# A change to a kernel

A Trainium2 kernel in Tile. Each change is traced through the code before it is run; then its result is given, and at the end why.

## The inputs

From the reference program:

~~~python
D_MODEL = 1024
BATCH = 1
SEQ = 256
DEPTH = 2
N_GROUPS = 4
GROUP_WIDTH = D_MODEL // N_GROUPS
MIX_WIDTH = N_GROUPS * GROUP_WIDTH
HEAD_DIM = 64
GROUP_HEADS = GROUP_WIDTH // HEAD_DIM
N_IN_SLICES = 10
ROPE_THETA = 10000.0
MOBA_BLOCK = 256
MOBA_TOPK = 3
MOBA_QCHUNK = 16
DILATED_CONFIGS = ((128, 1), (512, 4), (2048, 16))
GMLP_CHUNK = 128
GMLP_GROUPS = 4
CONV_WIDTH = 31
D_FF_DENSE = 2816
N_EXPERTS = 8
TOP_K = 2
D_FF_EXPERT = 3584
MOE_ROW_BLOCK = 256
N_DENSE_LAYERS = (DEPTH + 1) // 2
N_MOE_LAYERS = DEPTH // 2
NORM_EPS = 1e-6
NEG_INF = -1e30
ATTN_SCALE = HEAD_DIM ** -0.5
kernel_name = 'hybrid_moba_dilated_gmlp_conformer_moe_block'
~~~

The reference program's inputs, by name, type and shape:

~~~text
x: float32 [1, 256, 1024]
c: float32 [1, 1024]
positions: int32 [1, 256]
ada_w: float32 [2, 1024, 6144]
ada_b: float32 [2, 6144]
mix_pre_g: float32 [2, 1024]
mix_post_g: float32 [2, 1024]
ffn_pre_g: float32 [2, 1024]
ffn_post_g: float32 [2, 1024]
w_in: float32 [2, 1024, 2560]
w_out: float32 [2, 1024, 1024]
group_out_g: float32 [2, 4, 256]
gmlp_ws: float32 [2, 4, 128, 128]
gmlp_b: float32 [2, 4, 128]
conv_w: float32 [2, 31, 256]
conv_b: float32 [2, 256]
conv_ln_g: float32 [2, 256]
conv_ln_b: float32 [2, 256]
ffn_w_gate: float32 [1, 1024, 2816]
ffn_w_up: float32 [1, 1024, 2816]
ffn_w_down: float32 [1, 2816, 1024]
router_w: float32 [1, 1024, 8]
router_b: float32 [1, 8]
moe_w_gate: float32 [1, 8, 1024, 3584]
moe_w_up: float32 [1, 8, 1024, 3584]
moe_w_down: float32 [1, 8, 3584, 1024]
~~~

## The kernel

This version passes the check below. Parts that the changes do not touch are left out, as marked.

~~~python
import math
from contextlib import ExitStack, contextmanager
from functools import partial
import numpy as _np
import concourse.bass as bass
import concourse.tile as tile
from concourse import mybir
from concourse._compat import with_exitstack
F = mybir.dt.float32
FR = mybir.dt.float32r
I32 = mybir.dt.int32
AF = mybir.ActivationFunctionType
OP = mybir.AluOpType
P = 128
D = 1024
S = 256
KC = D // P
NL = 2
EPS = 1e-6
HD = 64
NE = 8
FF = 2816
FE = 3584
CW = 31
# ... lines 25 to 45 stand in the diff
               ("mix_post", NL * KC), ("ffn_post", NL * KC), ("group_g", NL * KC),
               ("conv_w", NL * 2 * CW), ("conv_b", NL * 2), ("gmlp_b", NL * 4), ("router", KC * NE),
               ("freq", 32)):
    VEC[_n] = (_o, _w)
    _o += _w
NV = _o
CON, CON2 = {}, {}
for _c, _l in ((CON, (("ident", P), ("ones", P), ("upper", P), ("iota", P), ("lower", NE * NE))),
# ... lines 54 to 59 left out
NCON, NCON2 = CON.pop(None), CON2.pop(None)
# ... lines 61 to 69 left out
def kernel_body(ctx: ExitStack, tc: tile.TileContext, a: dict):
    nc = tc.nc
    V, A, G, T, SY = nc.vector, nc.scalar, nc.gpsimd, nc.tensor, nc.sync
    const = ctx.enter_context(tc.tile_pool(name="const", bufs=1))
    rawp = ctx.enter_context(tc.tile_pool(name="rawp", bufs=RAW))
    hip = ctx.enter_context(tc.tile_pool(name="hip", bufs=HL))
    lop = ctx.enter_context(tc.tile_pool(name="lop", bufs=HL))
    small = ctx.enter_context(tc.tile_pool(name="small", bufs=3))
    mmp = ctx.enter_context(tc.tile_pool(name="mmp", bufs=4, space=bass.MemoryType.PSUM))
    trp = ctx.enter_context(tc.tile_pool(name="trp", bufs=2, space=bass.MemoryType.PSUM))
    accp = ctx.enter_context(tc.tile_pool(name="accp", bufs=2, space=bass.MemoryType.PSUM))
    gatep = ctx.enter_context(tc.tile_pool(name="gatep", bufs=1))
    sqp = ctx.enter_context(tc.tile_pool(name="sqp", bufs=1))
    hTp = ctx.enter_context(tc.tile_pool(name="hTp", bufs=1))
    early = ExitStack()
    pre = early.enter_context(tc.tile_pool(name="pre", bufs=1))
    rawp1 = early.enter_context(tc.tile_pool(name="rawp1", bufs=RAW1))
    con = const.tile([P, NCON], F, name="con")
# ... lines 88 to 90 left out
    rbias = const.tile([P, NE], F, name="rbias")
    posi = const.tile([P, 2], I32, name="posi")
    x = const.tile([P, 2, D], F, name="x")
    gw = pre.tile([P, NL, 4, P], F, name="gw")
    half_ = const.tile([P, 4], F, name="half")
# ... lines 96 to 99 left out
    def vc(n, i, w=KC):
        o = VEC[n][0] + i
        return vec[:, o:o + w]
    ident, ones = cn("ident"), cn("ones")
    def mm_t(name):
        return mmp.tile([P, 512], F, name=name, tag="mm")
    def tr_t(name):
# ... lines 107 to 124 stand in the diff
        low() if later is None else later.append(low)
        return hi, lo
    def split(src):
        raw = load(src)
        return [part(raw, i) for i in range(2)]
    region = ExitStack()
    def order(engines):
        region.close()
        region.enter_context(tc.manual_schedule(engines=engines))
    done = []
    @contextmanager
    def behind():
        with ExitStack() as s:
            for ins in done:
                s.enter_context(tc.issue_after(ins.ins))
            yield
    units = []
    ahead = {"half": 0, "raw": None, "parts": {}, "taken": 0}
    def half(later=None):
        u, i = divmod(ahead["half"], 2)
        if u < len(units):
            if i == 0:
                ahead["raw"] = load(units[u])
            ahead["parts"].setdefault(u, []).append(part(ahead["raw"], i, later))
            ahead["half"] += 1
    def take():
        u = ahead["taken"]
        ahead["taken"] += 1
        return ahead["parts"].pop(u)
    def mms(todo):
        for ps, xh, xl, w, off, n, first, last in todo:
            hi, o = w[off // HU][0], off % HU
            T.matmul(ps, fr(xh), fr(hi[:, o:o + n]), start=first, stop=False)
            T.matmul(ps, fr(xl), fr(hi[:, o:o + n]), start=False, stop=False)
        for ps, xh, xl, w, off, n, first, last in todo:
            lo, o = w[off // HU][1], off % HU
            T.matmul(ps, fr(xh), fr(lo[:, o:o + n]), start=False, stop=last)
# ... lines 162 to 169 left out
    def meansq(dst, src, n, of):
        junk = sqp.tile([P, n], F, name="junk", tag="junk")
        return A.activation(junk, src, AF.Square, scale=of ** -0.5, accum_out=dst)
    sil = pre.tile([P, KC], F, name="sil")
    sil32 = pre.tile([P, KC, 32], F, name="sil32")
    sc = pre.tile([P, 2, 2, 32], F, name="sc")
    mod = const.tile([P, NL, 6, KC], F, name="mod")
    def silu_c():
        V.tensor_scalar(sil, vc("c", 0), 0.5, None, op0=OP.mult)
        th = small.tile([P, KC], F, name="cth", bufs=1)
        A.activation(th, sil, AF.Tanh)
        V.scalar_tensor_tensor(sil, th, 1.0, sil, op0=OP.add, op1=OP.mult)
        V.tensor_copy(sil32, sil[:, :, None].to_broadcast([P, KC, 32]))
    def angles():
        with tc.tile_pool(name="ang", bufs=1) as angp:
# ... lines 185 to 187 left out
            for b in range(2):
                V.tensor_scalar(ang[:, b, :], vc("freq", 0, 32), posf[:, b:b + 1], None, op0=OP.mult)
# ... lines 190 to 193 left out
            for i, ph in enumerate((0.25, 0.0)):
# ... lines 195 to 199 left out
                V.scalar_tensor_tensor(r, k, -C1, ang, op0=OP.mult, op1=OP.add)
                V.scalar_tensor_tensor(r, k, -C2, r, op0=OP.mult, op1=OP.add)
                V.scalar_tensor_tensor(r, k, -C3, r, op0=OP.mult, op1=OP.add)
                if i == 0:
# ... lines 204 to 217 stand in the diff
                raw = load(a["ada_w"][l, s, u])
                for j in range(2):
                    k = 2 * u + j
                    junk = spare["pool"].tile([P, D], F, name="ajunk", tag="ajunk", bufs=1)
                    V.tensor_tensor_reduce(junk, raw[:, j * D:(j + 1) * D], spare["sil"], 1.0, 0.0, OP.mult, OP.add,
                                           accum_out=mod[:, l, s, k:k + 1])
# ... lines 224 to 230 stand in the diff
            for j in range(2):
                for n in range(2):
                    o = 32 * (2 * j + n)
                    T.matmul(ps[o:o + 32, :], sil32[:, 2 * u + j, :], raw[:, j * D + n * 512:j * D + (n + 1) * 512],
                             start=u == 0, stop=u == 3, tile_position=(0, o))
            yield
        acc = sqp.tile([P, D], F, name="arow", tag="k4", bufs=2)
        A.copy(acc[:, :512], ps)
        yield
        tp = tr_t("aps2")
        for k in range(4):
            T.transpose(tp[:, k, :], acc[:, k * P:(k + 1) * P], ident)
# ... lines 243 to 249 stand in the diff
            ps = tr_t("gps")
            for k in range(4):
                dg = small.tile([P, P], F, name="diag", tag="diag")
                V.tensor_scalar(dg, ident, cols[:, 4 * n + k:4 * n + k + 1], None, op0=OP.mult)
                T.matmul(ps[:, k, :], ones, dg, start=True, stop=True)
            A.copy(g[:, n * 512:(n + 1) * 512], ps.rearrange("p a b -> p (a b)"))
    def gate_rows(l, s):
        g = gatep.tile([P, D], F, name="gate", tag="gate")
        in_rows(g, mod[:, l, s, :])
        return g
    def prenorm(l, f):
        hT = [hTp.tile([P, KC, S], F, name=f"hT{i}", tag=f"hT{i}") for i in range(2)]
        xn = {}
        def scale(b):
            st = small.tile([P, 4], F, name="pst", tag="pst")
            for n in range(2):
                sq = meansq(st[:, n:n + 1], x[:, b, n * 512:(n + 1) * 512], 512, D)
            rsqrt(st[:, 2:3], st[:, 0:1], 1, st[:, 1:2], EPS)
            xn[b] = sqp.tile([P, D], F, name="xn", tag="k4", bufs=2)
            for g in range(2):
                sl = slice(g * 512, (g + 1) * 512)
                ins = V.tensor_scalar(xn[b][:, sl], x[:, b, sl], st[:, 2:3], None, op0=OP.mult)
            return ins, sq
        def turn(b):
            hf = sqp.tile([P, KC, P], F, name="hfl", tag="k4", bufs=2)
            for g in range(2):
# ... lines 276 to 287 left out
                A.copy(fr(hT[0][sl]), fl)
                V.tensor_sub(fr(hT[1][sl]), fl, hT[0][sl])
        return hT, scale, turn
    def firstnorm(l, f, pool):
        hT, scale, _ = prenorm(l, f)
        xT = pool.tile([P, KC, S], F, name="xT0")
        def before():
            for b in range(2):
                st = small.tile([P, 4], F, name="pst", tag="pst")
                for n in range(2):
                    meansq(st[:, n:n + 1], x[:, b, n * 512:(n + 1) * 512], 512, D)
                rsqrt(st[:, 2:3], st[:, 0:1], 1, st[:, 1:2], EPS)
                xn = sqp.tile([P, D], F, name="xn", tag="k4", bufs=2)
                for g in range(2):
                    sl = slice(g * 512, (g + 1) * 512)
                    V.tensor_scalar(xn[:, sl], x[:, b, sl], st[:, 2:3], None, op0=OP.mult)
                for g in range(2):
# ... lines 305 to 307 left out
                    V.tensor_copy(xT[:, 4 * g:4 * g + 4, b * P:(b + 1) * P], ps)
        def after():
            for g in range(4):
                fl = sqp.tile([P, 2, S], F, name="fl", tag="k4", bufs=2)
# ... lines 312 to 322 left out
    def postnorm(b, y, g, out=None, beside=lambda: None):
        st = small.tile([P, 4], F, name="qst", tag="qst")
        tt = sqp.tile([P, D], F, name="pnt", tag="k4", bufs=2)
        for n in range(2):
            meansq(st[:, n:n + 1], y[n], 512, D)
            sl = slice((1 - n) * 512, (2 - n) * 512)
            V.tensor_mul(tt[:, sl], y[1 - n], g[:, sl])
        rsqrt(st[:, 2:3], st[:, 0:1], 1, st[:, 1:2], EPS)
        beside()
        for n in range(2):
            sl = slice(n * 512, (n + 1) * 512)
            V.scalar_tensor_tensor(x[:, b, sl], tt[:, sl], st[:, 2:3], x[:, b, sl], op0=OP.mult, op1=OP.add)
            if out is not None:
                SY.dma_start(out[:, sl], x[:, b, sl])
    def finish(scale, turn, fill, last, y, g):
# ... lines 338 to 344 left out
        for fn in fill[:F1]:
# ... lines 346 to 351 left out
        def rest():
# ... lines 353 to 355 left out
    def mixer(l, hT, pending, close, spare):
        with ExitStack() as s:
# ... lines 358 to 401 left out
            def taps():
                cg = [mp.tile([P, S], F, name=f"cg{h}") for h in range(2)]
                for t in range(CW):
                    for h in range(2):
# ... lines 406 to 408 left out
                        src = xp[:, h, t:t + S]
# ... lines 410 to 425 left out
            def cout_a(b):
# ... lines 427 to 430 left out
                st, mv, rs = at["cst"], at["cmv"], at["crs"]
# ... lines 432 to 485 left out
            def gmlp_a(b):
# ... lines 487 to 491 left out
                st, mv, rs, gel = at["gst"], at["gmv"], at["grs"], at["gel"]
# ... lines 493 to 515 left out
            def group_a(g, b):
                st = small.tile([P, 2], F, name="mst", tag="mst")
# ... lines 518 to 536 left out
            acc = {}
# ... lines 538 to 548 left out
            gt = {}
# ... lines 550 to 600 left out
            def last(b):
# ... lines 602 to 608 left out
    def dense(l, hT, pending, close, spare):
        with ExitStack() as s:
            fp = s.enter_context(tc.tile_pool(name="ffn", bufs=1))
            f2 = spare["pool"] = s.enter_context(tc.tile_pool(name="ffn2", bufs=2))
            aT = [fp.tile([P, FF // P, S], F, name=f"aT{i}") for i in range(2)]
            ps, res = {}, {}
            later = {}
            pos = {"j": 0}
            spare["sil"] = fp.tile([P, D], F, name="silr")
# ... lines 618 to 645 left out
            def silu(i, n, b, p):
                res[i, b] = f2.tile([P, 512], F, name="g_", tag="g_", bufs=4)
                A.activation(res[i, b][:, :n], p[:, :n], AF.Silu)
            def times(i, n, b, p):
                V.tensor_mul(res[i, b][:, :n], res[i, b][:, :n], p[:, :n])
            def turned(i, n, b):
# ... lines 652 to 655 left out
                A.copy(fr(aT[0][sl]), tp[:, :n // P, :])
                V.tensor_sub(fr(aT[1][sl]), tp[:, :n // P, :], aT[0][sl])
            for i in range(6):
                n = 512 if i < 5 else 256
                for m in range(2):
                    if i == m == 0:
# ... lines 662 to 664 left out
                        w.append(take())
                        slot()
                        gu(i, n, m, 1, 0, w[1])
                        pending()
# ... lines 669 to 677 left out
            acc = [[acc_t("dn") for _ in range(2)], [mm_t("dn2") for _ in range(2)]]
            nu = FF // S
            def dn(u, b, w):
                for j in range(2):
                    k = 2 * u + j
                    sl = (slice(None), k, slice(b * P, (b + 1) * P))
                    mms([(acc[b][n], aT[0][sl], aT[1][sl], w, j * D + n * 512, 512, k == 0, k == FF // P - 1)
# ... lines 685 to 691 left out
            def last(b):
# ... lines 693 to 696 left out
            return close(last, lambda b: acc[b], lambda: spare["gate"])
    lg = const.tile([P, 2, NE], F, name="lg")
    rx = const.tile([P, 2], F, name="rx")
    above = const.tile([P, 2, NE], F, name="above")
    sel = const.tile([P, 2, NE], F, name="sel")
    rank = const.tile([P, 2, NE], F, name="rank")
    wr = const.tile([P, KC, NE], F, name="wr")
    psr = {}
    def router(l):
        ws = pre.tile([P, KC, NE], F, name="ws")
        cs = pre.tile([P, NE], F, name="cs")
        w = vc("router", 0, KC * NE).rearrange("p (k e) -> p k e", k=KC)
        V.tensor_tensor(wr, w, mod[:, l, 4, :, None].to_broadcast([P, KC, NE]), op=OP.mult)
        V.tensor_tensor(ws, w, mod[:, l, 3, :, None].to_broadcast([P, KC, NE]), op=OP.mult)
        V.tensor_reduce(cs, ws.rearrange("p k e -> p e k"), axis=mybir.AxisListType.X, op=OP.add)
# ... lines 712 to 718 stand in the diff
        for g in range(2):
            for k in range(4):
                T.transpose(ps[g][:, k, :], x[:, b, (4 * g + k) * P:(4 * g + k + 1) * P], ident)
        sq = [lambda g=g: meansq(st[:, g:g + 1], x[:, b, g * 512:(g + 1) * 512], 512, D) for g in range(2)]
        sq[0]()
        beside()
        for g in range(2):
            (V.tensor_copy if g else A.copy)(psr["xt"][:, 4 * g:4 * g + 4, b * P:(b + 1) * P], ps[g])
        sq[1]()
        rsqrt(rx[:, b:b + 1], st[:, 0:1], 1, st[:, 1:2], EPS)
    def logits(b):
        if b == 0:
            psr["lg"] = acc_t("logits")
        p = psr["lg"][:, b * NE:(b + 1) * NE]
        for k in range(KC):
            T.matmul(p, psr["xt"][:, k, b * P:(b + 1) * P], wr[:, k, :], start=k == 0, stop=k == KC - 1)
        psr[b] = p
    def choose(b):
        V.scalar_tensor_tensor(lg[:, b, :], psr[b], rx[:, b:b + 1], rbias, op0=OP.mult, op1=OP.add)
        bc = [P, NE, NE]
        g2 = small.tile([P, 2, NE, NE], F, name="ge", tag="diag")
        ge, gt_ = g2[:, 0], g2[:, 1]
        l0, l1 = lg[:, b, None, :].to_broadcast(bc), lg[:, b, :, None].to_broadcast(bc)
        V.tensor_tensor(ge, l0, l1, op=OP.is_ge)
        V.tensor_tensor(gt_, l0, l1, op=OP.is_gt)
        V.tensor_tensor(ge, ge, cn("lower").rearrange("p (e f) -> p e f", e=NE), op=OP.mult)
        V.tensor_tensor(ge, ge, gt_, op=OP.max)
        V.tensor_reduce(above[:, b], ge, axis=mybir.AxisListType.X, op=OP.add)
        V.tensor_scalar(sel[:, b], above[:, b], 1.5, None, op0=OP.is_lt)
        if b == 0:
            psr["rank"] = acc_t("rank")
            T.matmul(psr["rank"][:, :NE], cn("upper"), sel[:, 0], start=True, stop=True)
            T.matmul(psr["rank"][:, NE:2 * NE], ones, sel[:, 0], start=True, stop=False)
        else:
# ... lines 753 to 777 stand in the diff
            y = ep.tile([P, 2, D], F, name="y")
            def halves(b, n):
                sl = slice(n * 512, (n + 1) * 512)
                A.activation(fr(ht[0][:, b, sl]), x[:, b, sl], AF.Copy, scale=rx[:, b:b + 1])
                return lambda: V.scalar_tensor_tensor(fr(ht[1][:, b, sl]), x[:, b, sl], rx[:, b:b + 1], ht[0][:, b, sl],
                                                      op0=OP.mult, op1=OP.subtract)
            rp = s.enter_context(tc.tile_pool(name="route", bufs=1))
            m = rp.tile([P, 2], F, name="m")
            def weights():
                sf = sel.rearrange("p b e -> p (b e)")
                cps = tr_t("counts").rearrange("p a b -> p (a b)")
                T.matmul(cps[:, :2 * NE], ones, sf, start=True, stop=True)
                V.tensor_reduce(m, lg, axis=mybir.AxisListType.X, op=OP.max)
                V.tensor_tensor(gat, lg, m[:, :, None].to_broadcast([P, 2, NE]), op=OP.subtract)
                A.activation(gat, gat, AF.Exp)
                V.tensor_mul(gat, gat, sel)
                V.tensor_reduce(m, gat, axis=mybir.AxisListType.X, op=OP.add)
                V.reciprocal(m, m)
                V.tensor_tensor(gat, gat, m[:, :, None].to_broadcast([P, 2, NE]), op=OP.mult)
                V.tensor_copy(above.rearrange("p b e -> p (b e)"), cps[:, :2 * NE])
# ... lines 798 to 808 stand in the diff
                        fn()
                    if i + AHEAD < len(steps):
                        w[i + AHEAD] = take() if ahead["parts"] else split(steps[i + AHEAD][0])
                    if i < 0:
                        continue
                    _, use, follow = steps[i]
                    use(w.pop(i))
                    for delay, fn in follow:
                        if delay:
                            later.setdefault(i + delay, []).append(fn)
                        else:
                            fn()
# ... lines 821 to 831 stand in the diff
                        V.tensor_scalar(io, cn("iota"), float(base), None, op0=OP.add)
                    else:
                        io = cn("iota")
                    V.tensor_scalar(fr(oh[:, b, :]), io, rank[:, b, e:e + 1], sel[:, b, e:e + 1],
                                    op0=OP.is_equal, op1=OP.mult)
                def gather(tp, q, b, ks=range(4), js=range(2)):
                    for k in ks:
                        kk = 4 * q + k
                        for i in js:
                            T.matmul(tp[:, k, :], fr(ht[i][:, b, kk * P:(kk + 1) * P]), fr(oh[:, b, :]),
                                     start=k == i == b == 0, stop=k == 3 and i == b == 1)
                def modulate(tp, q, engine):
                    fl = sqp.tile([P, 4, P], F, name="fl", tag="k4", bufs=2)
                    for k in range(4):
                        sc_, sh_ = mod[:, l, 4, 4 * q + k:4 * q + k + 1], mod[:, l, 3, 4 * q + k:4 * q + k + 1]
                        if engine is V:
# ... lines 848 to 851 left out
                def parts(fl, q):
                    h_ = xe[:, 0, 4 * q:4 * q + 4, :]
                    A.copy(fr(h_), fl)
                    V.tensor_sub(fr(xe[:, 1, 4 * q:4 * q + 4, :]), fl, h_)
                def part(q):
# ... lines 857 to 859 left out
                    parts(modulate(tp, q, A), q)
                def route():
                    tp = [mm_t("xTp").rearrange("p (a b) -> p a b", a=4) for _ in range(2)]
# ... lines 863 to 865 left out
                    lo = [halves(b, n) for b in range(2) for n in range(2)]
                    half(low)
                    half(low)
                    lo[0]()
                    lo[1]()
# ... lines 871 to 873 left out
                    lo[2]()
                    ranks(1)
                    onehot(1)
                    lo[3]()
# ... lines 878 to 881 left out
                    parts(fl[0], 0)
                    parts(fl[1], 1)
                    low[1]()
                    for _ in range(3):
                        half()
                def back():
                    tp = tr_t("ohp")
                    for b in range(2):
                        T.transpose(tp[:, b, :], oh[:, b, :], ident)
                    for b in range(2):
                        T.matmul(tp[:, 2, :1], oh[:, b, :], gat[:, b, e:e + 1], start=b == 0, stop=b == 1)
                    A.copy(fr(ohT), tp[:, :2, :])
                    V.tensor_copy(gs, tp[:, 2, :1])
                return (xe, ohT, gs), [lambda: (onehot(0), onehot(1)), lambda: part(0), lambda: part(1), back, route]
            def scatter(acc, ohT, gs, end, fresh):
                eo = [sqp.tile([P, 2, 512], F, name=f"eo{j}", tag="k4", bufs=2) for j in range(2)]
                def weigh():
                    for n in range(2):
                        A.activation(fr(eo[0][:, n, :]), acc[n], AF.Copy, scale=gs)
                        V.scalar_tensor_tensor(fr(eo[1][:, n, :]), acc[n], gs, eo[0][:, n, :], op0=OP.mult,
                                               op1=OP.subtract)
                def add(b):
                    for n in range(2):
                        sp = end[b][n] if end else tr_t("scp").rearrange("p a b -> p (a b)")
                        for j in range(2):
                            T.matmul(sp, fr(ohT[:, b, :]), fr(eo[j][:, n, :]), start=j == 0 and not end, stop=j == 1)
                        yy = y[:, b, n * 512:(n + 1) * 512]
                        if fresh:
                            A.copy(yy, sp)
# ... lines 911 to 918 stand in the diff
                    steps.append((src, use, list(follow)))
                def start(e):
                    st["disp"][e], todo = dispatch(e, base)
                    return todo
                def up(e, i, m, u, h):
                    def use(w):
                        xe = st["disp"][e][0]
                        if u == 0:
                            h[m] = mm_t("egu")
                        for j in (0, 2):
                            mms([(h[m], xe[:, 0, 4 * u + jj, :], xe[:, 1, 4 * u + jj, :], w, jj * 512, 512,
# ... lines 930 to 936 stand in the diff
                def turn(h):
# ... lines 938 to 944 stand in the diff
                    V.tensor_sub(fr(h["aT"][1]), h["tp"], h["aT"][0])
                def down(e, i, u, h):
                    def use(w):
                        if i == u == 0:
                            st["acc"][e] = [acc_t("eacc") for _ in range(2)]
                        aT = h["aT"]
                        for j in range(2):
                            k = 4 * i + 2 * u + j
                            mms([(st["acc"][e][n], aT[0][:, 2 * u + j, :], aT[1][:, 2 * u + j, :], w, j * D + n * 512,
# ... lines 954 to 963 stand in the diff
                        e, i = tiles[n]
                        h = hs[n] = {}
                        for m in range(2):
                            for u in range(2):
                                follow = []
                                if u == 1:
# ... lines 970 to 984 stand in the diff
                                d = {}
# ... lines 986 to 1015 stand in the diff
                    for n in range(2):
# ... lines 1017 to 1034 stand in the diff
    units += [a["ffn_dn"][u] for u in range(FF // S)]
    units += [a["w_in"][1, n, u] for n in range(5) for u in range(2)] + [a["w_out"][1, g] for g in outs]
    units += [a["moe_gu"][m, 0, u] for m, u in ((0, 0), (0, 1), (1, 0))]
    def step(g):
        return lambda: next(g, None)
    def chain(*gs):
        for g in gs:
            yield from g
    order(MAN)
    SY.dma_start(vec, a["vec"])
    SY.dma_start(posi, a["pos"])
    silu_c()
    raws = [load(a["ada_w"][0, 1, u]) for u in range(4)]
    SY.dma_start(con, a["con"])
    for b in range(2):
        SY.dma_start(x[:, b, :], a["x"][b])
    angles()
    with tc.tile_pool(name="fnp", bufs=1) as fnp:
        hT, before, after = firstnorm(0, 0, fnp)
        ada = ada_t(0, 1, acc_t, raws)
        for _ in range(4):
            next(ada)
        before()
        next(ada)
        next(ada)
        for _ in ada_t(0, 0, acc_t):
            pass
        half()
        half()
        SY.dma_start(con2, a["con2"])
        SY.dma_start(gw, a["gmlp_w"])
        SY.dma_start(rows, bass.AP(tensor=a["rows"].tensor, offset=a["rows"].offset, ap=[[0, P], [1, NROW]]))
        SY.dma_start(rbias, bass.AP(tensor=a["router_b"].tensor, offset=a["router_b"].offset, ap=[[0, P], [1, NE]]))
        after()
        half()
        half()
    G.tensor_tensor(gw, gw, cn("tri")[:, None, None, :].to_broadcast([P, NL, 4, P]), op=OP.mult)
    ada = chain(ada_t(0, 2, mm_t), ada_t(0, 3, mm_t), ada_t(0, 4, acc_t))
    spare = {j: [step(ada)] for j in (5, 7, 9, 11, 12, 13, 14, 15, 16, 17, 18, 19, 20, 21, 22, 23, 24, 25)}
    spare[6] = [lambda: A.mul(rows, rows, 0.5)]
    nT, scale, turn = prenorm(0, 1)
# ... lines 1076 to 1098 stand in the diff
    c["ident"] = _np.eye(P)
    c["ones"] = _np.ones((P, P))
    c["upper"] = (i[:, None] < i[None, :])
    c["iota"] = _np.broadcast_to(i[None, :], (P, P))
    c["tri"] = (i[:, None] <= i[None, :])
# ... lines 1104 to 1107 left out
    c["lower"] = _np.broadcast_to(_np.tril(_np.ones((NE, NE)), -1).reshape(-1), (P, NE * NE))
    return [_np.concatenate([_np.asarray(c[n], _np.float32) for n in names], axis=1) for names in (CON, CON2)]
def _layout(inp):
# ... lines 1111 to 1113 left out
    out["x"] = g["x"].reshape(2, P, D)
    out["pos"] = _np.ascontiguousarray(g["positions"].reshape(2, P).T)
    cw = g["conv_w"].reshape(NL, CW, 2, P).transpose(3, 0, 2, 1).reshape(P, -1)
    vec = {"c": col(g["c"]), "ada_b": col(g["ada_b"]), "mix_pre": col(g["mix_pre_g"]), "ffn_pre": col(g["ffn_pre_g"]),
           "mix_post": col(g["mix_post_g"]), "ffn_post": col(g["ffn_post_g"]), "group_g": col(g["group_out_g"]),
           "conv_w": cw, "conv_b": col(g["conv_b"]), "gmlp_b": g["gmlp_b"].reshape(NL * 4, P).T,
           "router": g["router_w"].reshape(KC, P, NE).transpose(1, 0, 2).reshape(P, -1)}
# ... lines 1121 to 1125 left out
    out["router_b"] = g["router_b"].reshape(1, NE)
    out["gmlp_w"] = g["gmlp_ws"].transpose(3, 0, 1, 2)
    ada = g["ada_w"].reshape(NL, 4, 2, P, 6, D).transpose(0, 4, 1, 3, 2, 5).reshape(NL, 6, 4, P, UN)
    for l, s in ADA_V:
        w = g["ada_w"][l, :, s * D:(s + 1) * D].T.reshape(4, 2, P, D)
        ada[l, s] = w.transpose(0, 2, 1, 3).reshape(4, P, UN)
    out["ada_w"] = ada
    wi = g["w_in"].reshape(NL, D, 10, S)[:, :, [8, 9, 0, 1, 3, 4, 6, 7, 2, 5]]
    out["w_in"] = wi.reshape(NL, 2, 4, P, 5, 512).transpose(0, 4, 1, 3, 2, 5).reshape(NL, 5, 2, P, UN)
    out["w_out"] = g["w_out"].reshape(NL, 4, 2, P, D).transpose(0, 1, 3, 2, 4).reshape(NL, 4, P, UN)
    gu = []
    for n in ("ffn_w_gate", "ffn_w_up"):
        w = g[n][0]
        m = w[:, :2560].reshape(2, 4, P, 5, 512).transpose(3, 0, 2, 1, 4).reshape(10, P, UN)
        r = w[:, 2560:].reshape(KC, P, 256).transpose(1, 0, 2).reshape(1, P, UN)
        gu.append(_np.concatenate([m, r]))
    out["ffn_gu"] = _np.stack(gu)
    out["ffn_dn"] = g["ffn_w_down"][0].reshape(11, 2, P, D).transpose(0, 2, 1, 3).reshape(11, P, UN)
    gu = _np.empty((2, NE, 14, P, UN), _np.float32)
    for m, n in enumerate(("moe_w_gate", "moe_w_up")):
        gu[m].reshape(NE, 7, 2, P, 4, 512)[:] = g[n][0].reshape(NE, 2, 4, P, 7, 512).transpose(0, 4, 1, 3, 2, 5)
    out["moe_gu"] = gu
    out["moe_dn"] = g["moe_w_down"][0].reshape(NE, 14, 2, P, D).transpose(0, 1, 3, 2, 4).reshape(NE, 14, P, UN)
    return {k: _np.ascontiguousarray(v) for k, v in out.items()}
def kernel(**inputs):
    import concourse.bacc as _bacc
# ... lines 1152 to 1158 stand in the diff
        aps[name] = nc.dram_tensor(f"in_{name}_dram", v.shape, _mybir.dt.from_np(v.dtype), kind="ExternalInput").ap()
    aps["out"] = nc.dram_tensor("out_0_dram", (S, D), _mybir.dt.float32, kind="ExternalOutput").ap()
    with _tile.TileContext(nc) as tc:
        kernel_body(tc, aps)
    r = _run(nc, [arrays], core_ids=[0])
    return r.results[0]["out_0_dram"].reshape(1, S, D)
~~~

## The check

Each version is built for the chip and then run in the instruction-level simulator with its race detector on. The run must end, and the outputs must be finite and agree with the reference within bounds. A version can fail by a data race, a semaphore race, a deadlock, NaN or inf, wrong values, a read of memory that it has not written, or a refusal by the build. The simulator fills memory that was never written with NaN and refuses most reads of bytes that still belong to an earlier tile. Tile gives a tile its slot at its first write; tiles of one tag take their slots in the order in which the code first writes them, while other ready work may be reordered; a deadlock over slots is found when the kernel is built.

## Change 1, to the kernel above

~~~diff
--- before.py
+++ after.py
@@ -25,21 +25,21 @@
 UN = 2048
 HU = UN // 2
 RAW = 3
-RAW2 = 6
+RAW2 = 7
 HL = 6
 NPOOL = 12
 RAW1 = 1
 F1 = 2
 XC = 0
-R1 = 2
-R2 = 4
+R1 = 4
 CH = True
 LATE = 2
-OVER = 1
+OVER = 2
 AHEAD = 2
 MAN = {mybir.EngineType.Pool}
+ALL = {mybir.EngineType.Pool, mybir.EngineType.PE, mybir.EngineType.DVE, mybir.EngineType.Activation}
 BIG = 3.0e38
-ADA_V = tuple((1, s) for s in (0, 1, 3))
+ADA_V = tuple((1, s) for s in (0, 1, 3, 4))
 VEC = {}
 _o = 0
 for _n, _w in (("c", KC), ("ada_b", NL * 6 * KC), ("mix_pre", NL * KC), ("ffn_pre", NL * KC),
@@ -107,18 +107,23 @@
         return trp.tile([P, 4, P], F, name=name, tag="tr")
     def acc_t(name):
         return accp.tile([P, 512], F, name=name, tag="acc")
-    ring = {"n": 0, "pool": rawp1, "bufs": RAW1, "ready": []}
+    def raw_tile(pool):
+        return pool.tile([P, UN], F, name="raw", tag="raw")
+    ring = {"n": 0, "slots": [rawp] * RAW + [rawp1] * RAW1, "ready": []}
     def load(src):
         if ring["ready"]:
             return ring["ready"].pop(0)
-        i = ring["n"] % (RAW + (ring["bufs"] if ring["pool"] else 0))
+        t = raw_tile(ring["slots"][ring["n"] % len(ring["slots"])])
         ring["n"] += 1
-        t = (rawp if i < RAW else ring["pool"]).tile([P, UN], F, name="raw", tag="raw")
         SY.dma_start(t, src)
         return t
+    spill = {}
     def part(raw, i, later=None):
-        hi = hip.tile([P, HU], F, name="hi", tag="hi")
-        lo = lop.tile([P, HU], F, name="lo", tag="lo")
+        if spill:
+            hi, lo = spill["parts"][i]
+        else:
+            hi = hip.tile([P, HU], F, name="hi", tag="hi")
+            lo = lop.tile([P, HU], F, name="lo", tag="lo")
         A.copy(fr(hi), raw[:, i * HU:(i + 1) * HU])
         def low():
             V.tensor_sub(fr(lo), raw[:, i * HU:(i + 1) * HU], hi)
@@ -204,14 +209,14 @@
                     V.tensor_scalar(r, r, math.pi / 2, None, op0=OP.add)
                 V.tensor_scalar(r, r, 3.14159, -3.14159, op0=OP.min, op1=OP.max)
                 A.activation(sc[:, i], r, AF.Sin)
-    def ada_done(l, s, kept=None):
+    def ada_done(l, s):
         m = mod[:, l, s, :]
-        V.tensor_add(m, m, kept[:, 0] if kept is not None else vc("ada_b", (l * 6 + s) * KC))
+        V.tensor_add(m, m, vc("ada_b", (l * 6 + s) * KC))
         if s in (1, 4):
             V.scalar_tensor_tensor(m, m, 1.0, vc("mix_pre" if s == 1 else "ffn_pre", l * KC),
                                    op0=OP.add, op1=OP.mult)
         elif s in (2, 5):
-            V.tensor_mul(m, m, kept[:, 1] if kept is not None else vc("mix_post" if s == 2 else "ffn_post", l * KC))
+            V.tensor_mul(m, m, vc("mix_post" if s == 2 else "ffn_post", l * KC))
     def ada_v(l, ss):
         for s in ss:
             for u in range(4):
@@ -224,7 +229,7 @@
                 if u == 3:
                     ada_done(l, s)
                 yield
-    def ada_t(l, s, bank, raws=None, kept=None):
+    def ada_t(l, s, bank, raws=None):
         ps = bank("aps")
         for u in range(4):
             raw = raws[u] if raws else load(a["ada_w"][l, s, u])
@@ -243,7 +248,7 @@
         V.tensor_reduce(mod[:, l, s, :].rearrange("p (n k) -> p n k", n=2),
                         tp.rearrange("p k (j n c) -> p n k j c", j=2, n=2)[:, :, :, :, 0],
                         axis=mybir.AxisListType.X, op=OP.add)
-        ada_done(l, s, kept)
+        ada_done(l, s)
         yield
     def in_rows(g, cols):
         for n in range(2):
@@ -712,7 +717,7 @@
         cp = tr_t("cps").rearrange("p a b -> p (a b)")
         T.matmul(cp[:, :NE], ones, cs, start=True, stop=True)
         V.tensor_add(rbias, rbias, cp[:, :NE])
-        psr["xt"] = hTp.tile([P, KC, S], F, name="xt", tag="hT0")
+        psr["xt"] = hTp.tile([P, KC, S], F, name="xt", tag="hT1")
     def turnx(b, beside=lambda: None):
         st = small.tile([P, 4], F, name="rst", tag="pst")
         ps = [tr_t("rps") for _ in range(2)]
@@ -753,25 +758,23 @@
             T.matmul(psr["rank"][:, NE:2 * NE], cn("upper"), sel[:, 1], start=False, stop=True)
     def ranks(b):
         V.tensor_copy(rank[:, b], psr["rank"][:, b * NE:(b + 1) * NE])
-    def to_router(fill, last, y, g):
+    def to_router(last, y, g):
         last(0)
         postnorm(0, y(0), g())
         turnx(0)
         last(1)
-        order(None)
-        for fn in fill[:R1]:
-            fn()
+        order(ALL)
         logits(0)
-        for fn in fill[R1:R2]:
-            fn()
         postnorm(1, y(1), g(), None, lambda: choose(0) if CH else None)
         turnx(1, lambda: None if CH else choose(0))
         ranks(0)
-    def moe(l, last_ada):
+    def moe(l):
         with ExitStack() as s:
             ep = s.enter_context(tc.tile_pool(name="moe", bufs=1))
             e2 = s.enter_context(tc.tile_pool(name="moe2", bufs=2))
-            ring.update(n=0, bufs=RAW2, pool=s.enter_context(tc.tile_pool(name="rawp2", bufs=RAW2)))
+            rawp2 = s.enter_context(tc.tile_pool(name="rawp2", bufs=RAW2))
+            rawp3 = s.enter_context(tc.tile_pool(name="rawp3", bufs=1))
+            ring.update(n=0, slots=[rawp] * RAW + [rawp2] * RAW2 + [rawp3])
             ht = [ep.tile([P, 2, D], F, name=f"ht{i}") for i in range(2)]
             gat = ep.tile([P, 2, NE], F, name="gat")
             cnt = ep.tile([P, 1], I32, name="cnt")
@@ -798,11 +801,15 @@
                 V.tensor_add(above[:, 0, :], above[:, 0, :], above[:, 1, :])
                 V.tensor_reduce(m[:, 0:1], above[:, 0, :], axis=mybir.AxisListType.X, op=OP.max)
                 V.tensor_copy(cnt, m[:, 0:1])
-            def pipeline(steps, before, late=None):
+            def pipeline(steps, before, late, cut):
                 w, later = {}, {}
                 for i in range(-AHEAD, len(steps)):
                     if i == late:
                         order(MAN)
+                    if i == cut:
+                        for fn in later.pop(i, []):
+                            fn()
+                        overflow([src for src, _, _ in steps[i + AHEAD:]])
                     if i == 1 - AHEAD:
                         before()
                     for fn in later.pop(i, []):
@@ -821,11 +828,16 @@
                 for i in sorted(later):
                     for fn in later[i]:
                         fn()
+            def space(name, shape):
+                if not spill:
+                    return e2.tile(shape, F, name=name, tag=name)
+                i = ("disp", "dispT", "eT0", "eT1").index(name)
+                return spill["rest"][:, i * 512:i * 512 + shape[1] * P].rearrange("p (a b) -> p a b", b=P)
             def dispatch(e, base):
-                oh = e2.tile([P, 2, P], F, name="disp", tag="disp")
-                ohT = e2.tile([P, 2, P], F, name="dispT", tag="dispT")
-                gs = e2.tile([P, 1], F, name="gs", tag="gs")
-                xe = hTp.tile([P, 2, KC, P], F, name="xT", tag=f"hT{(e + 1) % 2}")
+                oh = space("disp", [P, 2, P])
+                ohT = space("dispT", [P, 2, P])
+                gs = e2.tile([P, 1], F, name="gs", tag="gs2" if base else "gs")
+                xe = hTp.tile([P, 2, KC, P], F, name="xT", tag=f"hT{(OVER + 1 if base else e) % 2}")
                 def onehot(b):
                     if base:
                         io = small.tile([P, P], F, name="io", tag="diag")
@@ -911,8 +923,9 @@
                         elif not end:
                             V.tensor_add(yy, yy, sp)
                 return [weigh, lambda: add(0), lambda: add(1)]
-            def experts(es, base, first=False, end=None):
+            def experts(base):
                 NT = FE // 512
+                es = range(NE)
                 steps = []
                 st = {"disp": {}, "acc": {}}
                 def step(src, use, follow=()):
@@ -930,7 +943,10 @@
                                   u + jj == 0, 4 * u + jj == KC - 1) for jj in (j, j + 1)])
                     return use
                 def silu(h):
-                    h["act"] = e2.tile([P, 512], F, name="act", tag="act")
+                    if base:
+                        h["act"] = sqp.tile([P, D], F, name="act", tag="k4", bufs=2)[:, :512]
+                    else:
+                        h["act"] = e2.tile([P, 512], F, name="act", tag="act")
                     A.activation(h["act"], h[0], AF.Silu)
                 def times(h):
                     V.tensor_mul(h["act"], h["act"], h[1])
@@ -938,7 +954,7 @@
                     tp = tr_t("etp")
                     for k in range(4):
                         T.transpose(tp[:, k, :], h["act"][:, k * P:(k + 1) * P], ident)
-                    h["aT"] = [e2.tile([P, 4, P], F, name=f"eT{j}", tag=f"eT{j}") for j in range(2)]
+                    h["aT"] = [space(f"eT{j}", [P, 4, P]) for j in range(2)]
                     h["tp"] = tp
                 def part(h):
                     A.copy(fr(h["aT"][0]), h["tp"])
@@ -954,10 +970,26 @@
                                   512, k == 0, k == FE // P - 1) for n in range(2)])
                     return use
                 def spread(e):
-                    for fn in scatter(st["acc"][e], *st["disp"][e][1:], st.get("end") if e == es[-1] else None,
-                                      first and e == es[0]):
+                    for fn in scatter(st["acc"][e], *st["disp"][e][1:], st.get("end") if e == NE - 1 else None,
+                                      e == base == 0):
                         yield fn()
-                tiles = [(e, i) for e in es for i in range(NT)]
+                if base:
+                    for e in range(NE):
+                        for fn in start(e)[:4]:
+                            fn()
+                        for i in range(NT):
+                            h = {}
+                            for m in range(2):
+                                for u in range(2):
+                                    up(e, i, m, u, h)(split(a["moe_gu"][m, e, 2 * i + u]))
+                            for fn in (silu, times, turn, part):
+                                fn(h)
+                            for u in range(2):
+                                down(e, i, u, h)(split(a["moe_dn"][e, 2 * i + u]))
+                        for _ in spread(e):
+                            pass
+                    return
+                tiles = [(e, i) for e in range(NE) for i in range(NT)]
                 hs = {}
                 for n in range(len(tiles) + 1):
                     if n < len(tiles):
@@ -970,15 +1002,16 @@
                                     follow = [(1, lambda h=h: silu(h))] if m == 0 else [
                                         (1, lambda h=h: times(h)), (2, lambda h=h: turn(h)), (2, lambda h=h: part(h))]
                                 step(a["moe_gu"][m, e, 2 * i + u], up(e, i, m, u, h), follow)
-                        if i == NT - 3 and e != es[-1]:
+                        if i == NT - 3 and e != NE - 1:
                             d = {}
                             s0 = steps[-4][2]
-                            nx = es[es.index(e) + 1]
-                            s0.append((1, lambda d=d, nx=nx: d.update(todo=start(nx))))
+                            s0.append((1, lambda d=d, e=e: d.update(todo=start(e + 1))))
                             for t in range(4):
                                 s0.append((2 + t, lambda d=d, t=t: d["todo"][t]()))
                     if n:
                         e, i = tiles[n - 1]
+                        if (e, i) == (OVER, 0):
+                            cut = len(steps)
                         for u in range(2):
                             follow = []
                             if i == NT - 1 and u == 1:
@@ -986,30 +1019,30 @@
                                 follow = [(1, lambda d=d, e=e: d.update(g=spread(e)))]
                                 follow += [(t, lambda d=d: next(d["g"])) for t in (1, 2, 3)]
                             step(a["moe_dn"][e, 2 * i + u], down(e, i, u, hs[n - 1]), follow)
-                if end:
-                    steps[-1][2].insert(0, (0, lambda: st.update(end=end())))
+                steps[-1][2].insert(0, (0, lambda: st.update(end=sums())))
                 def begin():
-                    todo = start(es[0])
-                    if first:
-                        todo[4]()
-                        steps[0][2].append((1, weights))
-                    else:
-                        for fn in todo[:3]:
-                            fn()
-                    steps[0][2].append((2, todo[3]))
-                pipeline(steps, begin, LATE if first else None)
-            def overflow(then):
-                pool, ready = ring["pool"], []
-                for m, u in ((0, 0), (0, 1), (1, 0), (1, 1), (0, 2), (0, 3)):
-                    t = pool.tile([P, UN], F, name="raw", tag="raw")
-                    SY.dma_start(t, a["moe_gu"][m, then, u])
-                    ready.append(t)
-                ring["pool"] = None
+                    todo = start(0)
+                    todo[4]()
+                    steps[0][2].extend([(1, weights), (2, todo[3])])
+                pipeline(steps, begin, LATE, cut)
+            def overflow(srcs):
+                gt.append(gate_rows(l, 5))
+                region.close()
+                ready = []
+                for src in srcs[:RAW2]:
+                    ready.append(raw_tile(rawp2))
+                    SY.dma_start(ready[-1], src)
                 over = nc.values_load(cnt[0:1, 0:1], min_val=0, max_val=S,
                                       skip_runtime_bounds_check_because="a count of tokens")
                 with tc.If(over > P):
-                    experts(list(range(NE)), P)
-                ring.update(pool=pool, n=0, ready=ready)
+                    spill.update(parts=[(hip.tile([P, HU], F, name="hi", tag="hi"),
+                                         lop.tile([P, HU], F, name="lo", tag="lo")) for _ in range(2)],
+                                 rest=raw_tile(rawp3))
+                    ring.update(n=0, slots=[rawp])
+                    experts(P)
+                    spill.clear()
+                ring.update(n=0, slots=[rawp] * RAW + [rawp3] + [rawp2] * RAW2, ready=ready)
+                order(MAN)
             def sums():
                 ps = [[mm_t("end") for _ in range(2)] for _ in range(2)]
                 for b in range(2):
@@ -1017,18 +1050,11 @@
                         T.matmul(ps[b][n], ident, y[:, b, n * 512:(n + 1) * 512], start=True, stop=False)
                 last.extend(ps)
                 return ps
-            last = []
-            experts(list(range(OVER + 1)), 0, True)
-            region.close()
-            for _ in range(2):
-                last_ada()
-            gt = gate_rows(l, 5)
-            overflow(OVER + 1)
-            order(MAN)
-            experts(list(range(OVER + 1, NE)), 0, end=sums)
+            last, gt = [], []
+            experts(0)
             region.close()
             for b in range(2):
-                postnorm(b, last[b], gt, a["out"][b * P:(b + 1) * P, :])
+                postnorm(b, last[b], gt[0], a["out"][b * P:(b + 1) * P, :])
     outs = (2, 3, 0, 1)
     units += [a["w_in"][0, n, u] for n in range(5) for u in range(2)] + [a["w_out"][0, g] for g in outs]
     units += [a["ffn_gu"][m, 2 * i + u] for i in range(6) for m in range(2) for u in range(2 if i < 5 else 1)]
@@ -1076,23 +1102,21 @@
     ada = ada_t(0, 5, acc_t)
     pending = mixer(0, hT, lambda: None, partial(finish, scale, turn, [step(ada)] * 4), spare)
     hT, scale, turn = prenorm(1, 0)
-    ada1 = ada_v(1, (0, 1, 3))
+    ada1 = ada_v(1, (0, 1, 3, 4))
     spare = {2 * i + 1: [step(ada if i in (6, 10) else ada1)] for i in range(33)}
     def gate():
         spare["gate"] = gate_rows(0, 5)
     ada2 = ada_t(1, 2, acc_t)
     spare[0] = [lambda: in_rows(spare["sil"], sil)]
     spare.setdefault(56, []).append(gate)
+    spare.setdefault(48, []).append(lambda: router(1))
     pending = dense(0, nT, pending, partial(finish, scale, turn, [step(ada2)] * 4), spare)
-    kept = const.tile([P, 2, KC], F, name="kept")
-    V.tensor_copy(kept[:, 0], vc("ada_b", 11 * KC))
-    V.tensor_copy(kept[:, 1], vc("ffn_post", KC))
-    ada4, ada5 = ada_t(1, 4, acc_t), ada_t(1, 5, mm_t, None, kept)
-    spare = {5: [step(ada2)], 8: [step(ada2)], 21: [step(ada4)] * 2, 22: [step(ada4)] * 2,
-             23: [half], 24: [step(ada4), step(ada4)], 25: [lambda: router(1)]}
-    mixer(1, hT, pending, partial(to_router, [step(ada5)] * 4), spare)
+    ada5 = ada_t(1, 5, acc_t)
+    spare = {5: [step(ada2)], 8: [step(ada2)], 21: [step(ada5)] * 2, 22: [step(ada5)] * 2, 23: [half], 24: [half],
+             25: [step(ada5)] * 2}
+    mixer(1, hT, pending, to_router, spare)
     early.close()
-    moe(1, step(ada5))
+    moe(1)
 def _constants():
     i = _np.arange(P)
     c = {}
@@ -1152,7 +1176,7 @@
     import concourse.tile as _tile
     from concourse import mybir as _mybir
     from concourse.bass_utils import run_bass_kernel_spmd as _run
-    nc = _bacc.Bacc("TRN2", target_bir_lowering=False, num_devices=1)
+    nc = _bacc.Bacc("TRN2", target_bir_lowering=False, num_devices=1, dynamic_dma_scratch_size=1024)
     arrays, aps = {}, {}
     for name, v in _layout(inputs).items():
         arrays[f"in_{name}_dram"] = v
~~~

### Trace

1. The hunks, in order.
 - Constants: RAW2 6→7, R1/R2 altered, OVER 1→2, new set `ALL`, `(1, 4)` added to ADA_V.
 - `load`: the ring becomes a list of pools. `part` takes fixed hi/lo tiles while `spill` is set.
 - `ada_done`, `ada_t`: the `kept` argument goes.
 - `router`: `xt` moves from tag hT0 to hT1.
 - `to_router`: fill goes, `order(ALL)` comes.
 - `moe`: new pool rawp3, an 11-slot ring.
 - `pipeline`: a `cut` that calls `overflow`.
 - `space`, `dispatch`: spill slices, tags gs2 and hT{(OVER+1)%2}.
 - `experts`: one pipeline, plus a serial base version under the If.
 - `overflow`: gate rows, seven prefetches, the spill tiles.
 - Driver: ada_v takes s=4, router moves to dense slot 48, ada5 replaces ada4, a half is added at slot 24.
 - `kernel`: `dynamic_dma_scratch_size=1024`.

2. Does `router(1)` at slot 48 read finished columns? `ada_v(1, (0, 1, 3, 4))` yields once per u, 16 times. Odd slots 2i+1 step it except i=6 and 10. Steps 1–6 fall on i=0..5, 7–9 on i=7..9, 10–16 on i=11..17, so the last is slot 35. `ada_done` for s=3 and s=4 precedes slot 48. rbias, ones and vec were loaded at the start, and pre is still open. The host layout transposes exactly the ADA_V entries, now including (1,4). It closes.

3. `kept` held bias and gain past `early.close()`. Does any ada_done still run after it? ada_t yields four times for u, once after the copy, once at the end: six. Slots 21 (2), 22 (2) and 25 (2) give six, all inside mixer 1. mod[:,1,5] is therefore complete before early closes, and `gate_rows(l, 5)` in overflow reads const memory.

4. `xt` is named at slot 48, while prenorm(1,0)'s hT1 is written later. Is that an inverted slot order? A slot is given at first write. hT1 is written as dense closes; xt in `turnx(0)`, after mixer 1's readers in the code. Then xe for expert 0 uses hT0, expert 1 hT1 (after logits), expert 2 hT0 (after expert 0's up steps). No cycle appears.

5. `order(ALL)` fixes PE, DVE, ACT and Pool to code order. logits(0) needs xt's columns for b=0, written in turnx(0). Its acc tile and the rank tile fill the two acc slots. `choose(0)` runs as beside, after postnorm's reads of y(1). Then come the transposes of turnx(1), then ranks(0). Each reader follows its writer, so a cycle of data waits does not arise in the visible lines. Which PSUM tags y uses in the mixer is left out.

6. Can the additional half at slot 24 break route? The mixer's own half calls are left out. `take()` at i=-2 runs before `before()`, so unit 0 must already be complete there. `half` does nothing once units run out, and route needs two real halves for `low[1]()`. With three halves done after slot 24, three remain, which suffices. The exact count rests on unseen lines.

7. Should a raw be half read when early closes, is it in rawp1, whose space is freed? Loads before the MoE units: 8 first ada + 14 + 12 + 4 + 22 + 11 + 16 + 4 + 14 = 105, then 4 for ada5 = 109. If unit 0 is loaded before ada5, its index is 105, or 109 after; 105%4=1 and 109%4=1. Unit 1 at slot 24 is index 110, 110%4=2. Slots 0–2 are rawp, which stays open. Closed on these counts.

8. Where is the cut? At n=15, after the four up steps of (2,1), tiles[14] is (2,0), so cut is the step of down(2,0,u=0). Expert 1's spread was queued with delays 1,2,3 from its last down, with four up steps between, so it ends before cut. At cut, `later.pop(i, [])` first runs times of (2,1), freeing both egu banks; turn and part of (2,1) wait for cut+1. Live over the If: act of (2,1), aT of (2,0), xe, oh, ohT and gs of expert 2.

9. Does the If body need any of those slots? Its act comes from sqp k4, its disp/dispT/eT0/eT1 from `spill["rest"]` columns 0–255, 512–767, 1024–1535 and 1536–2047, disjoint and inside 2048. gs2 is its own tag. xe takes hT{3%2}=hT1, while expert 2 holds hT0. acc: expert 1's pair was read by weigh, and expert 2's pair is first written after cut. PSUM mm and tr hold nothing live. k4 has two slots; act, fl and the eo pair follow one another with no holder left behind.

10. hi/lo: w[cut] and w[cut+1] are split already, four of six each. The spill pair takes the other two of each. `part` writes them again for each unit; tracked accesses order those writes behind the matmuls. Exactly enough.

11. Raw tiles: the seven prefetches go to rawp2 and hold all its slots across the If. The base ring is `[rawp]`, three slots, and rest is rawp3's single slot. Their earlier contents were all split. `ready` starts at steps[cut+2], and the next load is `w[cut+2]`, so first pop and first need match. After seven pops the ring runs rawp ×3, rawp3, rawp2. `ring["ready"]` is empty during the If, so base loads do not steal a prefetch.

12. Values: `e == base == 0` makes only expert 0's first pass a copy into y; the base pass adds. `st.get("end")` in the base pass is None. `sums` runs after the last down, and the base experts have long since added. `gt[0]` is filled at cut, before the closing postnorms. The closures overflow, last and gt exist by the time experts(0) runs.

13. Space: rawp2 grows by 8192 bytes and rawp3 adds 8192, together 16384. Dropping kept and adding gs2 roughly cancel. The Trainium skill says 16 KiB per partition is set aside for the software DMA descriptor rings; setting it to 1024, if counted per partition, returns 15360. Net growth is about 1 KiB. The total cannot be formed from the visible pools. Does anything need the rings? The printed DMAs are issued from `SY`, which the skill's DMA page puts on the hardware path without SBUF rings; Pool does a tensor_tensor.

14. Weighing: the riskiest new access is the base pass running in the middle of expert 2, and it closes on the hT1 tag, the spill columns and the two spare hi/lo slots. What remains open is about 1 KiB of space and the hidden half count. Neither shows a fault in the printed lines, so the version is expected to pass, with a build refusal over space as the next likeliest result.

Verdict before the run: it passes the check (chance of passing: 77 in 100).

### Result

The version passed the check.

## Why change 1 passed

A near version deadlocked:

~~~text
DeadlockException: Deadlock detected!
Tile disp_18498 (needed by I-18524, InstTensorScalarPtr from kernel.py::835) is waiting for a slot of tag 'disp' (without tag= or offset=, a tile's tag is its name) of pool 'moe2' (bufs=2); all of that tag's slots are held by disp_16284, disp_17391.
Tile hi_7104 (needed by I-7036, BassTileConditionalBlock from kernel.py::1024) is waiting for a slot of tag 'hi' (without tag= or offset=, a tile's tag is its name) of pool 'hip' (bufs=6); only 4 of that tag's slots are held (by hi_6942, hi_6946, hi_6965, hi_6969), but this control-flow block can't start until as many are free as its body uses.
[cut]
~~~

From that version to this one (the hunks that bear on the fault; 4 others are left out):

~~~diff
--- before.py
+++ after.py
@@ -108,16 +108,21 @@
     def acc_t(name):
         return accp.tile([P, 512], F, name=name, tag="acc")
-    ring = {"n": 0, "pool": rawp1, "bufs": RAW1, "ready": []}
+    def raw_tile(pool):
+        return pool.tile([P, UN], F, name="raw", tag="raw")
+    ring = {"n": 0, "slots": [rawp] * RAW + [rawp1] * RAW1, "ready": []}
     def load(src):
         if ring["ready"]:
             return ring["ready"].pop(0)
-        i = ring["n"] % (RAW + (ring["bufs"] if ring["pool"] else 0))
+        t = raw_tile(ring["slots"][ring["n"] % len(ring["slots"])])
         ring["n"] += 1
-        t = (rawp if i < RAW else ring["pool"]).tile([P, UN], F, name="raw", tag="raw")
         SY.dma_start(t, src)
         return t
+    spill = {}
     def part(raw, i, later=None):
-        hi = hip.tile([P, HU], F, name="hi", tag="hi")
-        lo = lop.tile([P, HU], F, name="lo", tag="lo")
+        if spill:
+            hi, lo = spill["parts"][i]
+        else:
+            hi = hip.tile([P, HU], F, name="hi", tag="hi")
+            lo = lop.tile([P, HU], F, name="lo", tag="lo")
         A.copy(fr(hi), raw[:, i * HU:(i + 1) * HU])
         def low():
@@ -801,4 +808,6 @@
                         order(MAN)
                     if i == cut:
+                        for fn in later.pop(i, []):
+                            fn()
                         overflow([src for src, _, _ in steps[i + AHEAD:]])
                     if i == 1 - AHEAD:
@@ -1012,17 +1027,20 @@
                 pipeline(steps, begin, LATE, cut)
             def overflow(srcs):
+                gt.append(gate_rows(l, 5))
                 region.close()
-                gt.append(gate_rows(l, 5))
-                pool, ready = ring["pool"], []
+                ready = []
                 for src in srcs[:RAW2]:
-                    t = pool.tile([P, UN], F, name="raw", tag="raw")
-                    SY.dma_start(t, src)
-                    ready.append(t)
-                ring["pool"] = None
+                    ready.append(raw_tile(rawp2))
+                    SY.dma_start(ready[-1], src)
                 over = nc.values_load(cnt[0:1, 0:1], min_val=0, max_val=S,
                                       skip_runtime_bounds_check_because="a count of tokens")
                 with tc.If(over > P):
+                    spill.update(parts=[(hip.tile([P, HU], F, name="hi", tag="hi"),
+                                         lop.tile([P, HU], F, name="lo", tag="lo")) for _ in range(2)],
+                                 rest=raw_tile(rawp3))
+                    ring.update(n=0, slots=[rawp])
                     experts(P)
-                ring.update(pool=pool, n=0, ready=ready)
+                    spill.clear()
+                ring.update(n=0, slots=[rawp] * RAW + [rawp3] + [rawp2] * RAW2, ready=ready)
                 order(MAN)
             def sums():
~~~

The tightest place is the conditional block in the middle of expert 2. At `cut` the split units `w[cut]` and `w[cut+1]` hold four `hi` and four `lo` slots of six (HL = 6). Their matmuls come after the block, so nothing frees them first.

The near version's message prints the deciding rule: the block "can't start until as many are free as its body uses", with `hi` held by four tiles. There, every `part` in the body took a fresh `hip.tile`, likely rotating through all six slots, while only two were free. The block waits for tiles that code behind it must release. The `disp_18498` wait is likely downstream, because its ids lie well after the block's I-7036.

Here `spill.update(parts=[...])` takes two `hi` and two `lo` once, and `hi, lo = spill["parts"][i]` rewrites them for each unit. Four plus two is six.

`for fn in later.pop(i, [])` before `overflow` runs `times` of tile (2,1). `silu` has already read the first of its two `egu` banks; `times` reads and releases the second, before a body that itself draws on the four `mm` slots. A second wait there is likely without it; the message is cut, so this is not shown. No output shows whether `over > P` held, so the branch's values may be not run.

On a chip. No chip run of this version is shown, and a pass in the simulator leaves that open.

The trace in hindsight. Step 10 decided it: "four of six each. The spill pair takes the other two of each" is the count that the near version's message confirms as to the four held `hi` slots. It does not state the message's rule that a block must find all the slots that its body uses free, or already held by tiles that the body uses, before it starts, but its count meets that rule. Step 8 correctly saw `times` run ahead of the block.

Two details of step 8 are false, though its conclusion stands. `times` does not free both `egu` banks: it reads only `h[1]`, and `silu` had read `h[0]` two steps earlier. `oh` of expert 2 is not live over the block: its last readers are in `back`, which ran before `cut`, and only `ohT` and `gs` go on to `scatter`. 

Steps 5, 6 and 7 leaned on left-out mixer lines: the tags of y, the number of `half` calls, and the load index at which the MoE units begin. Step 13 leaned on a guess about how the scratch size is counted. The pass settles that the kernel builds and fits, and that no deadlock arises. It does not confirm those counts themselves.

To carry over. When a Tile conditional is moved into the middle of a software pipeline, count for each tag the slots held by tiles that the body does not use and that code after the block still uses, and check that the rest are as many as the body uses under that tag.
